# A change to a kernel

A Trainium2 kernel in raw Bass. Each change is traced through the code before it is run; then its result is given, and at the end why.

## The inputs

From the reference program:

~~~python
D_MODEL = 1024
BATCH = 1
SEQ = 256
DEPTH = 2
RET_HEADS = 4
RET_QK_DIM = 128
RET_V_DIM = 256
RET_CHUNK = 128
SB_HEADS = 8
SB_HEAD_DIM = 128
SB_BLOCK = 128
D_FF = 4 * D_MODEL
ROPE_BASE = 10000.0
NORM_EPS = 1e-6
GN_EPS = 1e-5
RET_QK = RET_HEADS * RET_QK_DIM
RET_V = RET_HEADS * RET_V_DIM
SB_W = SB_HEADS * SB_HEAD_DIM
IN_SIZES = (RET_QK, RET_QK, RET_V, RET_V, SB_W, SB_W, SB_W, D_MODEL, D_MODEL)
D_IN = RET_QK * 2 + RET_V * 2 + SB_W * 3 + D_MODEL * 2
DEPTH_2 = 1
D_MIX = D_MODEL
POOL_WINDOWS = (2, 4, 8, 16)
POOL_GROUPS = len(POOL_WINDOWS)
POOL_CH = 64
POOL_WIDTH = POOL_GROUPS * POOL_CH
MAX_WIN = max(POOL_WINDOWS)
HGRN_WIDTH = D_MIX - POOL_WIDTH
HGRN_HEAD_DIM = 128
HGRN_HEADS = HGRN_WIDTH // HGRN_HEAD_DIM
CHUNK = 64
D_FF_2 = 4 * D_MODEL
RMS_EPS = 1e-5
IN_WIDTH = POOL_WIDTH + 4 * HGRN_WIDTH
_drawn_inputs = setup_inputs
def setup_inputs(seed=0):
    out = dict(first_inputs(seed))
    for name, value in second_inputs(seed + 1).items():
        if name != "x":
            out[name + "_2"] = value
    return out
def setup_inputs(seed=0):
    import zlib
    import numpy as np
    out = dict(_drawn_inputs(seed))
    spreads = {}
    factors = {'hgrn_norm_g_2': 2.67}
    for name, (base, spread) in spreads.items():
        noise = np.random.default_rng([zlib.crc32(name.encode()), seed]).standard_normal(out[name].shape)
        drawn = base * np.exp(spread * noise) if base else spread * noise
        out[name] = __import__('jax').numpy.asarray(drawn.astype(out[name].dtype))
    for name, factor in factors.items():
        out[name] = (out[name] * factor).astype(out[name].dtype)
    return out
~~~

## The kernel

This version passes the check below. Parts that the changes do not touch are left out, as marked.

~~~python
import math
from contextlib import ExitStack
import numpy as np
import concourse.bass as bass
from concourse import mybir
F32 = mybir.dt.float32
F32R = mybir.dt.float32r
U32 = mybir.dt.uint32
U8 = mybir.dt.uint8
ALU = mybir.AluOpType
ACT = mybir.ActivationFunctionType
X_AXIS = mybir.AxisListType.X
P = 128
D = 1024
T = 256
# ... lines 16 to 19 left out
RET_H, SB_H, HG_H = 4, 8, 6
# ... lines 21 to 51 left out
    def count(self, more=0, per=1):
        v = self.fixed // per + more
        for reg, stride in self.terms:
            v = reg * (stride // per) + v
        return v
def constants():
# ... lines 58 to 70 left out
    before = (s < t).astype(f)
    mask = np.concatenate([before, np.ones((P, P), f), before], 1)
    mask = np.where(mask > 0, f(0.0), f(NEVER)).astype(f)
    later = (s > t).astype(f)
    square = np.stack([np.eye(P, dtype=f), np.full((P, P), 1.0 / T, f), later, np.ones((P, P), f)], 1)
    levels = np.zeros((P, TILES, MASKS), f)
    for n, m in enumerate(LEVELS[:MASKED]):
# ... lines 78 to 81 left out
    for g, w in enumerate(WINDOWS):
# ... lines 83 to 85 left out
def build(nc, x, w_in, p_ret, p_sb, w_out, w_up, w_down, g_mix, g_mlp, g_final, norm_mix_g_2, w_in_2, pool_w_2,
# ... lines 87 to 89 left out
    with ctx:
        SLAB = 207 * 1024
        slab = ctx.enter_context(nc.sbuf_tensor("slab", [P, SLAB], U8))
        ROW = 2048
        base = -(-slab_base(nc, SLAB) // ROW) * ROW
        at = [0]
        def place(name, shape, dtype, offset=None):
            size = int(np.prod(shape[1:])) * mybir.dt.size(dtype)
            if offset is None:
                offset = at[0]
                at[0] += -(-size // 32) * 32
            assert base + offset + size <= slab_base(nc, 0), name
            return nc.alloc_sbuf_tensor_at(name, shape, dtype, offset=base + offset)
        PIECE = 2048
        HALVES = slice(0, PIECE // 2), slice(PIECE // 2, PIECE)
        raw_at = at[0]
        raw = place("raw", [P, SLOTS, PIECE], F32)
        w_lo = place("w_lo", [P, SLOTS, PIECE], F32R, raw_at)
        w_hi = place("w_hi", [P, SLOTS, PIECE], F32R)
        xs = place("xs", [P, TILES, D], F32)
        hT = place("hT", [P, KT, 2 * T], F32R)
        gain = place("gain", [P, 2, D], F32)
        htok_at = at[0]
        htok = place("htok", [P, TILES, D], F32)
        gain_row_at = htok_at + D * 4
        carry = place("carry", [P, 2, 2, T], F32)
        gain_row = place("gain_row", [P, D], F32, gain_row_at)
        ones_row = place("ones_row", [P, P], F32, gain_row_at + D * 4)
        sumsq = place("sumsq", [P, 4], F32)
        wide_sums = place("wide_sums", [P, 4], F32)
        wide_scale = place("wide_scale", [P, 2], F32)
        row_sumsq = place("row_sumsq", [P, 2], F32)
        row_scale = place("row_scale", [P, 2], F32)
        row_bias = place("row_bias", [P, 2], F32)
        meansq = place("meansq", [P, 2], F32)
        rstd = place("rstd", [P, 2], F32)
        powers = place("powers", [P, 2], F32)
        rms_eps = place("rms_eps", [P, 1], F32)
        norm_eps = place("norm_eps", [P, 2], F32)
        gn_eps = place("gn_eps", [P, 1], F32)
        v_sums = place("v_sums", [P, 2 * TILES], F32)
# ... lines 131 to 137 stand in the diff
        pool_w = place("pool_w", [P, 2, P], F32)
        at[0] = -(-at[0] // ROW) * ROW
        mix_c_at = at[0]
        decay_c = place("decay_c", [P, RET_H, CAUSAL], F32)
        mask_c = place("mask_c", [P, CAUSAL], F32)
        at[0] = -(-at[0] // ROW) * ROW
        sb_at = at[0]
        sbqk = place("sbqk", [P, SB_H // 2, 4, T], F32)
        sbT = place("sbT", [P, SB_H, 2 * T], F32R, sb_at)
        sbv = place("sbv", [P, TILES, D], F32)
        ret_at = at[0]
        retqkv = place("retqkv", [P, RET_H, 4, T], F32)
        retT = place("retT", [P, RET_H * 2, 2 * T], F32R, ret_at)
        u_at = at[0]
        gr = place("gr", [P, KT, T], F32)
        squares_at = at[0]
        gates = place("gates", [P, 2, KT, T], F32)
        zs = place("zs", [P, 2, CAUSAL], F32, htok_at)
# ... lines 156 to 161 stand in the diff
        ry = place("ry", [P, 2, 2, T], F32)
        rest_hi = place("rest_hi", [P, 2, CAUSAL], F32R, at[0])
        rest_lo = place("rest_lo", [P, 2, CAUSAL], F32R, htok_at)
        rsq = place("rsq", [P, 2, T], F32)
        rrstd = place("rrstd", [P, T], F32)
        gtmp = (place("gtmp", [P, 2, T], F32), place("gtmp_odd", [P, 2, T], F32, logw_at))
        squares_at += 2 * 2 * T * 4
        squares = place("squares", [P, D], F32, squares_at)
        uT = place("uT", [P, 3, 2, 2 * T], F32R, u_at)
        us = place("us", [P, 2, T], F32, y_at)
        junk = place("junk", [P, 2, HALF], F32, y_at)
        usq = place("usq", [P, 2, T], F32, y_at + 2 * T * 4)
        wide = place("wide", [P, TILES, D], F32, squares_at)
        wide_sq = place("wide_sq", [P, TILES, D], F32, squares_at + TILES * D * 4)
        counts_c = place("counts_c", [P, 2, T], F32, htok_at)
        at[0] = mix_c_at
        hz = place("hz", [P, TILES, HG_H, P], F32)
        ho = place("ho", [P, HG_H, T], F32, mix_c_at)
        he_at = at[0]
        he = place("he", [P, TILES, HG_H, P], F32)
        hg = place("hg", [P, HG_H, T], F32, he_at)
        hk_at = at[0]
        hk = place("hk", [P, TILES, HG_H, P], F32)
        o_scale = place("o_scale", [P, HG_H, T], F32, hk_at)
        yT_at = at[0]
        k_ring = place("k_ring", [P, K_RING, TILES, HG_H, P], F32)
        yT = place("yT", [P, KT, 2 * T], F32R, yT_at)
        aside_raw = place("aside_raw", [P, PIECE], F32, yT_at)
        aside_lo = place("aside_lo", [P, PIECE], F32R, yT_at)
        aside_hi = place("aside_hi", [P, PIECE], F32R, yT_at + PIECE * 4)
        k_cross = place("k_cross", [P, HG_H, P], F32)
        hq_at = at[0]
        hq = place("hq", [P, TILES, HG_H, P], F32)
        o_square = place("o_square", [P, HG_H, T], F32, hq_at)
        qp = place("qp", [P, TILES, HG_H, P], F32)
        spans = [hz] + [place(f"span{m}", [P, TILES, HG_H, P // m], F32) for m in LEVELS[1:]]
        hv = place("hv", [P, TILES, HG_H * P], F32)
        st = place("st", [P, TILES, HG_H, P], F32)
        cross = place("cross", [P, HG_H, P], F32)
        htmp = place("htmp", [P, 2, T], F32)
        pads = place("pads", [P, 5, 2, PAD + T], F32)
        pmix = place("pmix", [P, 2, T], F32)
        LB_LOGIT, LB_EXP, LB, ONE_LESS, HNORM, PSCALE, LB_INV, LB_P = range(8)
        ps = ctx.enter_context(nc.psum_tensor("ps", [P, 8, HALF], F32))
        def sem(name):
            return ctx.enter_context(nc.semaphore(name))
        raw_in = [sem(f"raw_in{i}") for i in range(SLOTS)]
        hi_ready = sem("hi_ready")
        lo_ready = sem("lo_ready")
        piece_used = sem("piece_used")
        pair_act = sem("pair_act")
        pair_free = sem("pair_free")
        consts_in, decay_in, masks_in = sem("consts_in"), sem("decay_in"), sem("masks_in")
        x_in = [sem("x_in0"), sem("x_in1")]
        ident_in, row_in, row_spread, first_half = (sem(n) for n in ("ident_in", "row_in", "row_spread", "first_half"))
        gain_in = [sem("gain_in0"), sem("gain_in1")]
        small_set = sem("small_set")
        x_ready, row_gained = sem("x_ready"), sem("row_gained")
        sq_ready = sem("sq_ready")
        wide_ready, wide_sq_ready, wide_step = (sem(n) for n in ("wide_ready", "wide_sq_ready", "wide_step"))
        mean_ready = sem("mean_ready")
        rstd_ready, root_log, wide_bias, wide_log, wide_root = (
            sem(n) for n in ("rstd_ready", "root_log", "wide_bias", "wide_log", "wide_root"))
        h_ready = sem("h_ready")
        h_hi, h_lo, row_sq, row_mean, row_ready = (sem(n) for n in ("h_hi", "h_lo", "row_sq", "row_mean", "row_ready"))
        h_turned = sem("h_turned")
        out_full = sem("out_full")
        down_full = sem("down_full")
        z_full, z_masked, z_abs, sb_exp, softplus, log_beta, neg_log_rest = (
            sem(n) for n in ("z_full", "z_masked", "z_abs", "sb_exp", "softplus", "log_beta", "neg_log_rest"))
        after_full, log_weight, weight_exp, sb_out, sb_hi, sb_lo = (
            sem(n) for n in ("after_full", "log_weight", "weight_exp", "sb_out", "sb_hi", "sb_lo"))
        ret_summed, square_rounded = sem("ret_summed"), sem("square_rounded")
        rest_rounded, rest_split = sem("rest_rounded"), sem("rest_split")
        turned, rope_cos, rope_sin, rope_done = (sem(n) for n in ("turned", "rope_cos", "rope_sin", "rope_done"))
        v_summed, ret_scores, ret_decayed, ret_out, ret_squared, ret_var = (
            sem(n) for n in ("v_summed", "ret_scores", "ret_decayed", "ret_out", "ret_squared", "ret_var"))
        ret_log, ret_rstd, ret_normed, ret_gated, ret_hi, ret_lo = (
            sem(n) for n in ("ret_log", "ret_rstd", "ret_normed", "ret_gated", "ret_hi", "ret_lo"))
        gate_clamped, gate_exp, gate_soft, gate_max, gate_sig, gate_done = (
            sem(n) for n in ("gate_clamped", "gate_exp", "gate_soft", "gate_max", "gate_sig", "gate_done"))
        branch_a, branch_b, merged, merged_hi, merged_lo = (
            sem(n) for n in ("branch_a", "branch_b", "merged", "merged_hi", "merged_lo"))
        u_squared, u_hi, u_lo = (sem(n) for n in ("u_squared", "u_hi", "u_lo"))
        consts2_in, cols_in, pads_zero, pool_w_zero, pool_w_in = (
            sem(n) for n in ("consts2_in", "cols_in", "pads_zero", "pool_w_zero", "pool_w_in"))
        lb_step, pool_step, pool_full, pool_hi = (
            sem(n) for n in ("lb_step", "pool_step", "pool_full", "pool_hi"))
        f_clamped, f_exp, f_soft, f_sig, f_k, f_done, span_done = (
            sem(n) for n in ("f_clamped", "f_exp", "f_soft", "f_sig", "f_k", "f_done", "span_done"))
        silu_clamped, silu_exp, silu_soft, silu_sig, silu_done, g_scaled = (
            sem(n) for n in ("silu_clamped", "silu_exp", "silu_soft", "silu_sig", "silu_done", "g_scaled"))
        q_ready, k_even, k_odd, pairs_full, placed_dve, placed_act = (
            sem(n) for n in ("q_ready", "k_even", "k_odd", "pairs_full", "placed_dve", "placed_act"))
        o_full, o_copied, o_squared, o_mean, o_log, o_rstd, o_normed, o_gated, o_hi, y_lo = (
            sem(n) for n in ("o_full", "o_copied", "o_squared", "o_mean", "o_log", "o_rstd", "o_normed", "o_gated",
                             "o_hi", "y_lo"))
# ... lines 259 to 264 stand in the diff
                                           ("wout", 4))
                 for i in range(n)]
        MIXER[4:12] = [(name, i) for i in range(4) for name in ("sbq", "sbk")]
        assert len(MIXER) == MIX_PIECES
        def mixer_piece(k):
            return MIXER[k]
        def mixer_use(k):
            return sum(1 for name, i in MIXER[:k] if name not in ("sbv", "rv") or i % 2)
        def use_of(name, i, L):
            return Place(mixer_use(MIXER.index((name, i))), (L, LAYER_USES))
        BY_TILE = [(0, 0), (0, 1), (1, 0), (1, 1)]
        def token_bank(t, c):
            return 4 + 2 * t + c
        GATES = {"rg": 0, "ga": 4, "gb": 8, "psb": 12}
        GATE_OUT = [None] * 4 + [(0, i) for i in range(4)] + [(1, i) for i in range(4)]
        def gate_at(kind, i):
            return GATES[kind] + i
        def stages(k):
            todo = []
            for name, at_piece in (("sb_after", 9), ("sb_out", 11), ("sb_rest", 8), ("sb_logs", 7), ("sb_scores", 6)):
                for p in range(SB_H // 2):
                    if k == at_piece + 3 * p:
                        todo.append((name, p))
            if k in (18, 19):
                todo.append(("rotate", k - 18))
            for name, at_piece in (("ret_var", 26), ("ret_out", 24), ("ret_scores", 22)):
                for h in range(RET_H):
                    if k == at_piece + 2 * h:
                        todo.append((name, h))
            return todo
        def swapped(i):
            return gates[:, 0, 0:4, :] if i else ry[:, :, :, :].rearrange("p a e t -> p (a e) t")
        def ring_piece(k):
            assert k != 1
            return Place(DEPTH * LAYER_PIECES + k - (k > 1))
        def mixer2_piece(k):
            for name, n in (("f", 3), ("q", 3), ("pool", 1), ("v", 3), ("g", 3), ("wout", 4)):
                if k < n:
                    return name, k
# ... lines 304 to 317 left out
        def blocks(tile, m, later):
            start, to_other = (m, ROW_HEADS - m) if later else (0, ROW_HEADS + m)
            return strided(tile, start, (to_other, TILES), (2 * m, ROW_HEADS // (2 * m)), (1, m))
        def other(n, later):
            m = LEVELS[n]
            count = ROW_HEADS // m
            start, to_other = (1, count - 1) if later else (0, count + 1)
            v = strided(spans[n], start, (to_other, TILES), (2, count // 2), (1, 1))
            return v.to_broadcast([P, TILES, count // 2, m])
        def keys_from(n, later, half):
            m = LEVELS[n]
            if n:
                start, step = later * ROW_HEADS, m
            else:
                start, step = (ROW_HEADS, m - ROW_HEADS) if later else (0, ROW_HEADS + m)
            return strided(k_level(n), start + half * 2 * m, (4 * m, ROW_HEADS // (4 * m)), (step, 2), (1, m))
        def keys_to(n, later, half):
            m = LEVELS[n]
            start, step = (0, ROW_HEADS + m) if later == half else (ROW_HEADS, m - ROW_HEADS)
# ... lines 337 to 348 left out
        def _(sp):
# ... lines 350 to 361 left out
            def mlp_loads(piece, up, down, beside=None):
# ... lines 363 to 374 left out
                for j, source in enumerate((ups[14], ups[15], downs[13], downs[14], downs[15])):
# ... lines 376 to 385 left out
            sp.dma_start(sq_c[:, 0, :], square[:, 0]).then_inc(ident_in, 16)
            for L in range(DEPTH):
                for k in range(MIX_PIECES):
# ... lines 389 to 409 left out
                    if k == 3 and L == 0:
                        sp.dma_start(sq_c[:, 1:4, :], square[:, 1:4]).then_inc(masks_in, 16)
# ... lines 412 to 426 left out
                    if k == 16 and L == 1:
                        sp.wait_ge(pool_w_zero, 1)
                        for g in range(len(WINDOWS)):
                            lo = 64 * (g % 2)
                            sp.dma_start(pool_w[lo:lo + 64, g // 2, lo:lo + 64], pool_w_2[0, g]).then_inc(pool_w_in, 16)
# ... lines 432 to 459 left out
        def _(pe):
            def mm(o, lhsT, rhs, start, stop):
                return pe.matmul(o, lhsT, rhs, start=start, stop=stop)
# ... lines 463 to 466 left out
            def across(piece, use, moving):
# ... lines 468 to 470 left out
                for m in range(2):
                    for k in range(KT):
                        c = k * 256 + m * P
                        mm(ps[:, 2 * use.slot(2) + m, :], w_hi[:, s, c:c + P], moving[:, k, :], k == 0, False)
                pe.wait_ge(lo_ready, piece.count(1))
                for m in range(2):
                    for k in range(KT):
                        c = k * 256 + m * P
                        last = mm(ps[:, 2 * use.slot(2) + m, T:2 * T], w_lo[:, s, c:c + P], moving[:, k, 0:T], False,
                                  k == KT - 1)
                last.then_inc(piece_used, 1)
            def three(o, stationary, t, hi, lo, start, stop):
                a, b = stationary[:, t * P:(t + 1) * P], stationary[:, T + t * P:T + (t + 1) * P]
                mm(o, a, hi, start, False)
                mm(o, a, lo, False, False)
                return mm(o, b, hi, False, stop)
# ... lines 487 to 492 left out
            def hi_products(piece, use, t):
# ... lines 494 to 502 left out
                for m in range(2):
                    bank = ps[:, 2 * use.slot(2) + m, :].rearrange("p (s t) -> p s t", s=2)
                    for k in range(KT):
                        both = hT[:, k, :].rearrange("p (s t) -> p s t", s=2)
                        mm(bank[:, :, tokens], w[:, k * 256 + m * P:k * 256 + (m + 1) * P],
                           both[:, :, tokens], t == 0 and k == 0, False)
            def lo_products(piece, use):
# ... lines 510 to 515 left out
                for m in range(2):
                    bank = ps[:, 2 * use.slot(2) + m, T:2 * T]
                    for k in range(KT):
                        last = mm(bank, w[:, k * 256 + m * P:k * 256 + (m + 1) * P], hT[:, k, 0:T], False, k == KT - 1)
# ... lines 520 to 531 left out
            def down_products(piece, slot, t, c, first, last_one):
                hi, lo = split_ready(piece)
                for k in range(2):
                    w = slice(k * D + c * HALF, k * D + (c + 1) * HALF)
                    last = three(ps[:, 4 + 2 * t + c, :], uT[:, slot, k, :], t, hi[:, w], lo[:, w],
# ... lines 537 to 543 left out
            def mlp(n, stage, piece, use, then=None):
# ... lines 545 to 555 left out
                for t in range(TILES):
                    for j, slot in enumerate((1, 0, 2)):
# ... lines 558 to 568 left out
            def out_products(piece, i, t, moving):
                hi, lo = split_ready(piece)
                for k in range(4):
                    w = slice(k * HALF, (k + 1) * HALF)
                    last = three(ps[:, 4 + 2 * t + i % 2, :], moving[:, 4 * (i // 2) + k, :], t, hi[:, w], lo[:, w],
# ... lines 574 to 586 left out
            def causal(bank, lhs0, lhs1, rhs):
                mm(bank[:, 0:T], lhs0, rhs, True, True)
                return mm(bank[:, T:CAUSAL], lhs1, rhs[:, P:T], True, True)
            pe.wait_ge(small_set, 7)
            pe.wait_ge(row_in, 16)
            for c in range(2):
                mm(ps[:, 2 + c, :], ones_row[0:1, :], gain_row[0:1, c * HALF:(c + 1) * HALF], True, True).then_inc(row_spread, 1)
            pe.wait_ge(pool_w_zero, 1)
            for n in (2 * P, P):
                mm(ps[:, 1, 0:n], pool_w[:, 0, :], pool_w[:, :, :].rearrange("p b c -> p (b c)")[:, 0:n], True, True)
            pe.wait_ge(ident_in, 16)
            for L in range(DEPTH):
                mixer_norm = Place(0, (L, 2))
                if not L:
                    turn_tile(mixer_norm, 0, 0)
                    turn_tile(mixer_norm, 0, 1)
                    mm(ps[:, 1, 0:P], pool_w[:, 0, :], pool_w[:, 0, :], True, True)
                def stage(name, i):
                    pair, head = Place(i, (L, SB_H // 2)), Place(i, (L, RET_H))
# ... lines 606 to 610 left out
                        last.then_inc(z_full, 1)
                    elif name == "sb_after":
                        pe.wait_ge(rest_split, pair.count(1))
                        pe.wait_ge(square_rounded, 1)
                        if i:
                            pe.wait_ge(sb_lo, pair.count(0))
                        for j in range(2):
                            bank = ps[:, 6 + j, :]
                            hi, lo = rest_hi[:, j, :], rest_lo[:, j, :]
                            mm(bank[:, 0:CAUSAL], later, hi, True, False)
                            mm(bank[:, 0:CAUSAL], later, lo, False, False)
                            mm(bank[:, P:T], ones, hi[:, T:CAUSAL], False, False)
                            last = mm(bank[:, P:T], ones, lo[:, T:CAUSAL], False, True)
                        last.then_inc(after_full, 1)
                    elif name == "sb_out":
                        pe.wait_ge(weight_exp, pair.count(1))
                        pe.wait_ge(pair_free, use_of("sbv", 2 * (i // 2), L).count(3))
                        for j in range(2):
                            o = ps[:, 6, j * T:(j + 1) * T]
                            c = (2 * i + j) * P
                            mm(o, sbv[:, 0, c:c + P], wts[:, j, 0:T], True, False)
                            last = mm(o[:, P:T], sbv[:, 1, c:c + P], wts[:, j, T:CAUSAL], False, True)
                        last.then_inc(sb_out, 1)
                    elif name == "ret_scores":
                        pe.wait_ge(rope_done, Place(1, (L, 2)).count(1))
                        if i:
                            pe.wait_ge(ret_decayed, head.count(0))
                        k = retqkv[:, i, 1, :]
                        causal(ps[:, 4, :], k[:, 0:P], k[:, P:T], retqkv[:, i, 0, :]).then_inc(ret_scores, 1)
                    elif name == "ret_out":
                        pe.wait_ge(ret_decayed, head.count(1))
                        pe.wait_ge(ret_gated, head.count(0))
                        pe.wait_ge(ret_squared, head.count(0))
                        pe.wait_ge(pair_free, use_of("rv", 2 * (i // 2), L).count(3))
                        for e in range(2):
                            o = ps[:, 5, e * T:(e + 1) * T]
                            mm(o, retqkv[:, i, 2, e * P:(e + 1) * P], rs[:, 0:T], True, False)
                            last = mm(o[:, P:T], retqkv[:, i, 3, e * P:(e + 1) * P], rs[:, T:CAUSAL], False, True)
                        last.then_inc(ret_out, 1)
# ... lines 650 to 657 stand in the diff
                    use = Place(mixer_use(k), (L, LAYER_USES))
                    if kind in ("sbv", "rv"):
                        def products(j, t, half):
                            hi, lo = split_ready(piece + j)
                            row = i % 2 + j
                            for kk in (2 * half, 2 * half + 1):
                                w = slice(kk * HALF, (kk + 1) * HALF)
                                last = three(ps[:, 2 * use.slot(2) + t, :], hT[:, 4 * row + kk, :], t, hi[:, w], lo[:, w],
                                             row == 0 and kk == 0, row == 1 and kk == 3)
                            return last
                        def first_tile(j, between=None):
                            s, o = (piece + j).slot(SLOTS), ps[:, 2 * use.slot(2), :]
                            pe.wait_ge(h_hi, at_start + 1 + j)
                            for kk in range(4):
                                pe.wait_ge(hi_ready, (piece + j).count(0) * 2 + 1 + kk // 2)
                                mm(o, hT[:, 4 * j + kk, 0:P], w_hi[:, s, kk * HALF:(kk + 1) * HALF], (j, kk) == (0, 0), False)
                            pe.wait_ge(h_lo, at_start + 1 + j)
                            for kk in range(4):
                                mm(o, hT[:, 4 * j + kk, T:T + P], w_hi[:, s, kk * HALF:(kk + 1) * HALF], False, False)
                            if between:
                                between()
                            pe.wait_ge(lo_ready, (piece + j).count(1))
                            for kk in range(4):
                                mm(o, hT[:, 4 * j + kk, 0:P], w_lo[:, s, kk * HALF:(kk + 1) * HALF], False, (j, kk) == (1, 3))
                        if i % 2 == 0:
                            pe.wait_ge(pair_free, use.count(1))
                        if k == 0:
                            at_start = mixer_norm.count(0) * 4
                            def turn_second():
                                turn_tile(mixer_norm, 1, 0)
                                turn_tile(mixer_norm, 1, 1)
                            first_tile(0)
                            first_tile(1, turn_second)
                            pe.wait_ge(h_lo, at_start + 3)
                            products(0, 1, 0)
                            products(0, 1, 1).then_inc(piece_used, 1)
                            pe.wait_ge(h_lo, at_start + 4)
                            products(1, 1, 0)
# ... lines 696 to 724 left out
            def joined(piece, use, between):
                hi, lo = split_ready(piece)
                pe.wait_ge(pair_free, use.count(1))
                for m in range(2):
                    o = ps[:, 2 * use.slot(2) + m, 0:T]
                    for k in range(KT):
                        c = k * 256 + m * P
                        mm(o, hi[:, c:c + P], hT[:, k, 0:T], k == 0, False)
                        mm(o, hi[:, c:c + P], hT[:, k, T:2 * T], False, False)
                        last = mm(o, lo[:, c:c + P], hT[:, k, 0:T], False, k == KT - 1)
# ... lines 735 to 737 left out
            def pairs(kind, i):
                if kind == "diag":
                    pe.wait_ge(f_k, 2 * (i + 1))
                    pe.wait_ge(silu_done, i + 1)
                    for j in range(4):
                        h, t = 2 * i + j // 2, j % 2
                        last = mm(ps[:, 4 + i, j * P:(j + 1) * P], hk[:, t, h, :], hq[:, t, h, :], True, True)
                elif kind == "level":
# ... lines 746 to 754 left out
                    for h in range(HG_H if i else 0):
                        last = mm(o[:, h * P:(h + 1) * P].rearrange("p (t b m) -> p t b m", t=TILES, m=m),
                                  k_level(i)[:, 0, h, :], later_queries(i, h), True, True)
                    for j in range(0 if i else HG_H * TILES):
                        h, t = j // TILES, j % TILES
                        queries = qp[:, t, h, :].rearrange("p (b two) -> p b two", two=2)[:, :, 1 - t]
                        last = mm(o[:, j * CHUNK:(j + 1) * CHUNK], hk[:, t, h, :], queries, True, True)
                elif kind == "cross":
# ... lines 763 to 767 left out
                    for h in range(HG_H):
                        last = mm(o[:, h * P:(h + 1) * P], k_cross[:, h, :], qp[:, 1, h, :], True, True)
                last.then_inc(pairs_full, 1)
            def slot(n):
                for kind, i in PAIR_SLOTS.get(n, ()):
                    if kind == "out":
                        pe.wait_ge(placed_act, CROSS - MASKED + 1)
                        for r in range(DIAGS):
                            for j in range(2):
                                h = 2 * r + j
                                o, c = ps[:, 4 + r, j * T:(j + 1) * T], slice(h * P, (h + 1) * P)
                                mm(o[:, 0:P], hv[:, 0, c], st[:, 0, h, :], True, True)
                                mm(o[:, P:T], hv[:, 0, c], cross[:, h, :], True, False)
                                last = mm(o[:, P:T], hv[:, 1, c], st[:, 1, h, :], False, True)
                            last.then_inc(o_full, 1)
                    elif kind == "mean":
                        pe.wait_ge(pool_step, 9)
                        pe.wait_ge(pool_w_in, 16 * len(WINDOWS))
                        for b in range(2):
                            last = mm(ps[:, 7, b * T:(b + 1) * T], pool_w[:, b, :], pmix[:, b, :], True, True)
                        last.then_inc(pool_full, 1)
                        for r in range(DIAGS):
                            pe.wait_ge(o_copied, r + 1)
                            pe.wait_ge(o_squared, r + 1)
                            mm(ps[:, 4 + r, :], mean_w, o_square[:, 2 * r:2 * r + 2, :], True, True).then_inc(o_mean, 1)
                    else:
                        pairs(kind, i)
            for k in range(MIX2_PIECES):
                kind, i = mixer2_piece(k)
                piece, use = k != 1 and ring_piece(k), Place(use0 + k)
                if kind == "v":
                    hi, lo = split_ready(piece)
                    pe.wait_ge(pair_free, use.count(1))
                    for t in range(TILES):
                        if t == 1:
                            slot(2 * k)
                        for kk in range(KT):
                            w = slice(kk * 256, (kk + 1) * 256)
                            last = three(ps[:, 2 * use.slot(2) + t, 0:256], hT[:, kk, :], t, hi[:, w], lo[:, w],
# ... lines 807 to 820 left out
        def _(act):
# ... lines 822 to 895 left out
            for L in range(DEPTH):
# ... lines 897 to 920 left out
                def stage(name, i):
                    pair, head = Place(i, (L, SB_H // 2)), Place(i, (L, RET_H))
# ... lines 923 to 937 left out
                    elif name == "ret_out":
                        act.wait_ge(ret_out, head.count(1))
                        act.activation(rsq[:, :, :], ps[:, 5, :].rearrange("p (e t) -> p e t", e=2),
                                       ACT.Square).then_inc(ret_squared, 1)
                    elif name == "ret_var":
                        act.wait_ge(ret_var, head.count(1))
                        act.activation(rrstd[:, :], ps[:, 7, 0:T], ACT.Ln, bias=gn_eps[:, 0:1]).then_inc(ret_log, 1)
                        act.wait_ge(ret_log, head.count(1))
# ... lines 946 to 1073 left out
            def put(n):
# ... lines 1075 to 1083 left out
                for t in range(TILES):
                    for b in range(CHUNK // m):
                        rows, later = (slice(2 * m * b + m * n, 2 * m * b + m * n + m) for n in (t, 1 - t))
                        last = act.activation(st[rows, t, :, later], o[rows, :, t, m * b:m * (b + 1)], ACT.Copy)
# ... lines 1088 to 1167 left out
        def _(pool):
# ... lines 1169 to 1184 left out
            pool.memset(gn_eps[:, :], GN_EPS).then_inc(small_set, 1)
            pool.memset(norm_eps[:, 0:1], NORM_EPS).then_inc(small_set, 1)
            pool.memset(norm_eps[:, 1:2], RMS_EPS).then_inc(small_set, 1)
            pool.memset(ones_row[0:1, :], 1.0).then_inc(small_set, 1)
            pool.wait_ge(small_set, 7)
            pool.sem_inc(piece_used, SLOTS)
            pool.sem_inc(pair_free, 2)
            pool.sem_inc(h_ready, 8)
            pool.sem_inc(gain_in[0], 16)
            pool.sem_inc(row_gained, 4)
            pool.sem_inc(mean_ready, 2)
            for L in range(DEPTH):
                if L:
                    means(Place(L), NORM_EPS)
                else:
                    for t in range(TILES):
                        pool.wait_ge(x_in[t], 16)
                        pool.sem_inc(x_ready, 2)
                for k in range(MIX_PIECES):
                    kind, i = mixer_piece(k)
                    if k == 20 and L == 1:
                        lbs = [hcol[:, r, :] for r in (LB_LOGIT, LB_EXP, LB, ONE_LESS)]
                        pool.wait_ge(cols_in, 64)
                        pool.tensor_tensor(lbs[1], lbs[0], lbs[0], ALU.subtract).then_inc(lb_step, 1)
                        pool.wait_ge(lb_step, 3)
                        pool.tensor_tensor(hcol[:, LB_P, :], lbs[1], hcol[:, LB_INV, :], ALU.mult).then_inc(lb_step, 1)
                        pool.wait_ge(lb_step, 4)
                        pool.tensor_tensor(lbs[2], hcol[:, LB_P, :], hcol[:, LB_P, :], ALU.subtract).then_inc(lb_step, 1)
                        pool.wait_ge(lb_step, 5)
                        pool.tensor_scalar(lbs[3], lbs[2], -1.0, 1.0, ALU.mult, ALU.add).then_inc(lb_step, 1)
                    done = gate_at(kind, i) - 1 if kind in GATES else -1
                    if 0 <= done < RET_H:
                        pool.wait_ge(gate_sig, Place(done, (L, 12)).count(1))
                        g = gr[:, 2 * done:2 * done + 2, :]
                        pool.tensor_tensor(g, g, gtmp[done % 2][:, :, :], ALU.mult).then_inc(gate_done, 1)
                    for name, i in stages(k):
                        pair = Place(i, (L, SB_H // 2))
                        if name == "ret_out":
# ... lines 1223 to 1228 stand in the diff
                            v = retqkv[:, :, i, :]
                            pool.tensor_tensor(v, v, rope_c[:, 0:1, :].to_broadcast([P, RET_H, T]),
                                               ALU.mult).then_inc(rope_cos, 1)
                mlp(Place(0, (L, 1)), norm_eps[:, 0:1])
            first = DEPTH * LAYER_PIECES
            for t in range(TILES):
                c = slice(t, t + 1)
                pool.wait_ge(sq_ready, 8 + 2 * t + 1)
                pool.tensor_scalar(row_bias[:, c], sumsq[:, 2 * t:2 * t + 1], NORM_EPS, RMS_EPS,
                                   ALU.add, ALU.mult).then_inc(wide_step, 1)
                pool.wait_ge(wide_sq_ready, 2 * t + 1)
                pool.wait_ge(wide_step, 2 * t + 1)
                pool.tensor_tensor(row_bias[:, c], row_bias[:, c], wide_sums[:, 2 * t:2 * t + 1],
                                   ALU.add).then_inc(wide_step, 1)
                pool.wait_ge(sq_ready, 8 + 2 * (t + 1))
                pool.tensor_scalar(meansq[:, c], sumsq[:, 2 * t:2 * t + 1], sumsq[:, 2 * t + 1:2 * t + 2], NORM_EPS,
                                   ALU.add, ALU.add).then_inc(mean_ready, 1)
                pool.wait_ge(mean_ready, 4 + (t + 1))
                pool.tensor_tensor(rstd[:, c], meansq[:, c], powers[:, 0:1], ALU.pow).then_inc(rstd_ready, 1)
            pool.wait_ge(wide_sq_ready, 4)
            pool.memset(pads[:, :, :, 0:PAD], 0.0).then_inc(pads_zero, 1)
            mlp(Place(2), norm_eps[:, 1:2])
            means(Place(3), RMS_EPS)
        @block.vector
        def _(dve):
            def convert(piece, halves=(0, 1)):
                s = piece.slot(SLOTS)
                for n in halves:
                    half = HALVES[n]
                    dve.wait_ge(hi_ready, piece.count(0) * 2 + (n + 1))
                    last = dve.tensor_tensor(w_lo[:, s, half], raw[:, s, half], w_hi[:, s, half].bitcast(F32),
                                             ALU.subtract)
                if n:
                    last.then_inc(lo_ready, 1)
            def split_lo(o, hi, value):
                return dve.tensor_tensor(o, value, hi.bitcast(F32), ALU.subtract)
            def add_cross(use, o):
                dve.wait_ge(pair_act, use.count(1))
# ... lines 1267 to 1295 left out
            def mlp(n, h, stage, piece, use, more, aside=False):
# ... lines 1297 to 1343 left out
                if aside:
                    dve.wait_ge(aside_hi_ready, 1)
                    for half in HALVES:
                        last = dve.tensor_tensor(aside_lo[:, half], aside_raw[:, half], aside_hi[:, half].bitcast(F32),
                                                 ALU.subtract)
# ... lines 1349 to 1354 left out
            for L in range(DEPTH):
# ... lines 1356 to 1390 left out
                def stage(name, i):
                    pair, head = Place(i, (L, SB_H // 2)), Place(i, (L, RET_H))
# ... lines 1393 to 1400 left out
                    elif name == "sb_logs":
# ... lines 1402 to 1404 left out
                        dve.scalar_tensor_tensor(out=logw[:, :, :], in0=zs[:, :, :], scalar=0.0, in1=soft[:, :, :],
                                                 op0=ALU.min, op1=ALU.subtract).then_inc(log_beta, 1)
# ... lines 1407 to 1412 left out
                    elif name == "sb_after":
                        dve.wait_ge(after_full, pair.count(1))
                        dve.tensor_tensor(logw[:, :, :], logw[:, :, :], ps[:, 6:8, 0:CAUSAL],
                                          ALU.subtract).then_inc(log_weight, 1)
# ... lines 1417 to 1429 left out
                    elif name == "ret_scores":
                        dve.wait_ge(ret_scores, head.count(1))
                        dve.wait_ge(decay_in, 16)
                        dve.tensor_tensor(rs[:, :], ps[:, 4, 0:CAUSAL], decay_c[:, i, :], ALU.mult).then_inc(ret_decayed, 1)
                    elif name == "ret_out":
                        dve.wait_ge(ret_squared, head.count(1))
                        dve.wait_ge(gate_done, head.count(1))
                        dve.tensor_tensor(ry[:, i % 2, :, :], ps[:, 5, :].rearrange("p (e t) -> p e t", e=2),
                                          gr[:, 2 * i:2 * i + 2, :], ALU.mult).then_inc(ret_gated, 1)
                    elif name == "ret_var":
                        y = ry[:, i % 2, :, :]
                        dve.wait_ge(ret_rstd, head.count(1))
                        dve.wait_ge(ret_gated, head.count(1))
                        dve.tensor_tensor(y, y, rrstd[:, :].unsqueeze(1).to_broadcast([P, 2, T]), ALU.mult).then_inc(ret_normed, 1)
                        dve.wait_ge(ret_normed, head.count(1))
                        dve.tensor_copy(retT[:, 2 * i:2 * i + 2, 0:T], y).then_inc(ret_hi, 1)
                        dve.wait_ge(ret_hi, head.count(1))
# ... lines 1447 to 1455 left out
                for k in range(MIX_PIECES):
# ... lines 1457 to 1491 left out
                        elif kind == "psb" or i == 0:
                            dve.wait_ge(branch_b, Place((i - 1) % 4, (L, 4)).count(1))
                        else:
                            dve.wait_ge(merged_lo, Place(i - 1, (L, 4)).count(1))
                        if kind == "psb" and i == 3:
                            dve.wait_ge(gate_sig, Place(11, (L, 12)).count(1))
                        branch = gtmp[0][:, :, :]
                        add_cross(use, branch)
                        rows = slice(2 * i, 2 * i + 2)
                        part = Place(i, (L, 4))
                        dve.wait_ge(pair_free, use.count(3))
                        if kind == "psb":
                            dve.tensor_tensor(gates[:, 1, rows, :], gates[:, 1, rows, :], branch,
                                              ALU.mult).then_inc(branch_b, 1)
                        else:
                            dve.tensor_tensor(branch, gates[:, 0, rows, :], branch,
                                              ALU.mult).then_inc(branch_a, 1)
                            dve.wait_ge(branch_a, part.count(1))
                            dve.tensor_tensor(branch, gates[:, 1, rows, :], branch,
                                              ALU.add).then_inc(merged, 1)
                            dve.wait_ge(merged, part.count(1))
                            dve.tensor_copy(hT[:, rows, 0:T], branch).then_inc(merged_hi, 1)
                            dve.wait_ge(merged_hi, part.count(1))
                            split_lo(hT[:, rows, T:2 * T], hT[:, rows, 0:T], branch).then_inc(merged_lo, 1)
                    if kind in ("rg", "ga", "gb"):
                        n = gate_at(kind, i)
                        dve.wait_ge(pair_free, use.count(3))
                        if n >= 2:
                            dve.wait_ge(gate_sig, Place(n - 2, (L, 12)).count(1))
                        if 2 <= n < 6:
                            dve.wait_ge(gate_done, Place(n - 2, (L, RET_H)).count(1))
                        dve.tensor_scalar(gtmp[n % 2][:, :, :], gate_in(n), GATE_FLOOR, None, ALU.max).then_inc(gate_clamped, 1)
                        if n:
                            gate_larger(n - 1)
                    if k < MIX_PIECES - 2:
                        convert(piece + AHEAD)
                    if k == 20 and L == 1:
                        dve.wait_ge(lb_step, 2)
# ... lines 1530 to 1536 stand in the diff
                    Place(MIX_USES, (L, LAYER_USES)), True, L == 1)
            first, use0 = DEPTH * LAYER_PIECES, DEPTH * LAYER_USES
            dve.wait_ge(gain_in[0], 3 * 16)
            def wide_sum(t, c):
                q = quarter(t, c)
                down_sum(Place(3), Place(3), Place(1), Place(first - MLP_PIECES), t, c)
                dve.wait_ge(x_ready, 4 * 4 + (2 * t + c + 1))
                dve.tensor_tensor(wide[:, t, q], xs[:, t, q], gain[:, 0, q], ALU.mult).then_inc(wide_ready, 1)
            def wide_gained(t, c):
                q = quarter(t, c)
                dve.wait_ge(wide_ready, 2 * t + c + 1)
                dve.wait_ge(gain_in[1], 3 * 16)
                dve.tensor_tensor(htok[:, t, q], wide[:, t, q], gain[:, 1, q], ALU.mult).then_inc(row_gained, 1)
            def wide_rows(t):
                dve.wait_ge(wide_root, t + 1)
                for c in range(2):
                    q = quarter(t, c)
                    dve.wait_ge(row_gained, 8 + (2 * t + c + 1))
                    dve.tensor_scalar(htok[:, t, q], htok[:, t, q], wide_scale[:, t:t + 1], None,
                                      ALU.mult).then_inc(h_ready, 1)
            wide_sum(0, 0)
            wide_sum(0, 1)
            wide_gained(0, 0)
            wide_gained(0, 1)
            wide_rows(0)
            turned_lo(Place(4), 0, 0)
            turned_lo(Place(4), 0, 1)
            wide_sum(1, 0)
            wide_sum(1, 1)
            wide_gained(1, 0)
            wide_gained(1, 1)
            wide_rows(1)
            turned_lo(Place(4), 1, 0, -1)
            turned_lo(Place(4), 1, 1, -1)
            convert(ring_piece(2))
            def forget_in(i, use):
                z = hz[:, :, 2 * i:2 * i + 2, :]
                if i < 2:
# ... lines 1575 to 1676 left out
            def pool_means():
# ... lines 1678 to 1683 left out
                dve.tensor_tensor(pmix[:, :, :], pmix[:, :, :], pads[:, 0, :, PAD:],
                                  ALU.subtract).then_inc(pool_step, 1)
# ... lines 1686 to 1702 left out
            for k in range(MIX2_PIECES):
# ... lines 1704 to 1771 left out
                if k == 11:
                    dve.wait_ge(pool_hi, 2)
                    for b in range(2):
                        dve.scalar_tensor_tensor(out=yT[:, b, T:2 * T], in0=ps[:, 7, b * T:(b + 1) * T],
                                                 scalar=hcol[:, PSCALE, b:b + 1], in1=yT[:, b, 0:T].bitcast(F32),
                                                 op0=ALU.mult, op1=ALU.subtract).then_inc(y_lo, 1)
# ... lines 1778 to 1813 left out
~~~

## The check

Each version is built for the chip and then run in the instruction-level simulator with its race detector on. The run must end, and the outputs must be finite and agree with the reference within bounds. A version can fail by a data race, a semaphore race, a deadlock, NaN or inf, wrong values, a read of memory that it has not written, or a refusal by the build. The simulator fills memory that was never written with NaN and refuses most reads of bytes that still belong to an earlier tile. The race detector takes semaphore waits and drains, with what follows from them, as order. Queue order serves between TensorE's matmuls and transposes, except in the row-tile case below; on another engine it does not order a compute instruction's write after an earlier compute instruction's read, whatever the distance. It also counts as data races, when nothing orders them, two engines on one PSUM bank and 32-partition quadrant, reads included; two matmuls from different row tiles of one tiling mode into one bank and quadrant; and two Pool instructions in which different Q7 cores both read or both write the same 16 partitions, the cores being counted from each operand's start partition. A wait on an engine's compute instruction covers its earlier compute instructions. Most reads of SBUF or PSUM bytes last written under another tensor's name are refused, padding included.

## Change 1, to the kernel above

~~~diff
--- before.py
+++ after.py
@@ -131,7 +131,7 @@
         sq_r = place("sq_r", [P, 4, P], F32R, at[0])
         sq_c = place("sq_c", [P, 4, P], F32)
         ident, mean_w = (sq_c[:, i, :] for i in (0, 1))
-        later, ones = sq_r[:, 2, :], sq_r[:, 3, :]
+        mean_r, later, ones = (sq_r[:, i, :] for i in (1, 2, 3))
         rope_c = place("rope_c", [P, 2, T], F32)
         levels_c = place("levels_c", [P, TILES, MASKS], F32)
         hcol = place("hcol", [P, 8, HG_H], F32)
@@ -156,6 +156,7 @@
         soft = place("soft", [P, 2, CAUSAL], F32, htok_at + 2 * CAUSAL * 4)
         logw_at = at[0]
         logw = place("logw", [P, 2, CAUSAL], F32)
+        var_hi, var_lo = (place(f"var_{n}", [P, T], F32R, at[0] + i * T * 4) for i, n in enumerate(("hi", "lo")))
         wts = place("wts", [P, 2, CAUSAL], F32)
         rs = place("rs", [P, CAUSAL], F32)
         y_at = at[0]
@@ -259,6 +260,7 @@
         aside_in, aside_hi_ready, aside_lo_ready, aside_used = (
             sem(n) for n in ("aside_in", "aside_hi_ready", "aside_lo_ready", "aside_used"))
         last_row, out_sent = sem("last_row"), sem("out_sent")
+        var_rounded, var_split = sem("var_rounded"), sem("var_split")
         block = ctx.enter_context(nc.Block())
         MIXER = [(name, i) for name, n in (("sbv", 4), ("sbq", 4), ("sbk", 4), ("rq", 2), ("rk", 2),
                                            ("rv", 4), ("rg", 4), ("ga", 4), ("gb", 4), ("psb", 4), ("pret", 4),
@@ -650,8 +652,10 @@
                     elif name == "ret_var":
                         if i == 0:
                             pe.wait_ge(sb_lo, Place(3, (L, 4)).count(1))
-                        pe.wait_ge(ret_summed, head.count(1))
-                        mm(ps[:, 7, 0:T], mean_w, rsq[:, 0, :], True, True).then_inc(ret_var, 1)
+                        pe.wait_ge(var_split, head.count(1))
+                        pe.wait_ge(square_rounded, 1)
+                        mm(ps[:, 7, 0:T], mean_r, var_hi[:, :], True, False)
+                        mm(ps[:, 7, 0:T], mean_r, var_lo[:, :], False, True).then_inc(ret_var, 1)
                 for k in range(MIX_PIECES):
                     kind, i = mixer_piece(k)
                     piece = Place(k, (L, LAYER_PIECES))
@@ -1223,6 +1227,13 @@
                             head = Place(i, (L, RET_H))
                             pool.wait_ge(ret_squared, head.count(1))
                             pool.tensor_tensor(rsq[:, 0, :], rsq[:, 0, :], rsq[:, 1, :], ALU.add).then_inc(ret_summed, 1)
+                            pool.wait_ge(ret_summed, head.count(1))
+                            if i:
+                                pool.wait_ge(ret_var, head.count(0))
+                            pool.tensor_copy(var_hi[:, :], rsq[:, 0, :]).then_inc(var_rounded, 1)
+                            pool.wait_ge(var_rounded, head.count(1))
+                            pool.tensor_tensor(var_lo[:, :], rsq[:, 0, :], var_hi[:, :].bitcast(F32),
+                                               ALU.subtract).then_inc(var_split, 1)
                         elif name == "rotate":
                             pool.wait_ge(turned, Place(i, (L, 2)).count(1))
                             pool.wait_ge(consts_in, 16)
@@ -1530,7 +1541,7 @@
                         dve.reciprocal(hcol[:, LB_INV, :], hcol[:, LB_EXP, :]).then_inc(lb_step, 1)
                     if k == 5 and not L:
                         dve.wait_ge(masks_in, 32)
-                        dve.tensor_copy(sq_r[:, 2:4, :], sq_c[:, 2:4, :]).then_inc(square_rounded, 1)
+                        dve.tensor_copy(sq_r[:, 1:4, :], sq_c[:, 1:4, :]).then_inc(square_rounded, 1)
                     for s in stages(k):
                         stage(*s)
                 mlp(Place(1, (L, 2)), Place(1, (L, 2)), Place(0, (L, 1)), Place(MIX_PIECES, (L, LAYER_PIECES)),
~~~

### Trace

1. The hunks, in order.
 - `mean_r, later, ones = (sq_r[:, i, :] for i in (1, 2, 3))` adds a view of block 1 of `sq_r`. `later` and `ones` keep blocks 2 and 3.
 - `var_hi, var_lo` are two F32R tensors of [128, 256], 1024 bytes per partition each, at the offset of `wts`. `at[0]` does not advance.
 - Semaphores `var_rounded` and `var_split` are added.
 - PE `ret_var` waits on `var_split` and `square_rounded`, then runs two matmuls into `ps[:, 7, 0:T]`.
 - Pool `ret_out` adds a copy into `var_hi` and a subtract into `var_lo`.
 - The DVE rounding copy widens from blocks 2:4 to blocks 1:4 of `sq_c` and `sq_r`.

2. Placement of the variance halves. With CAUSAL = 384 (T plus P, from `rhs[:, P:T]` and the `[T:CAUSAL]` slices), `wts` takes 2*384*4 = 3072 bytes. `var_hi` is bytes 0..1023 and `var_lo` is bytes 1024..2047 of it. Neither reaches `rs`. Total space does not grow.

3. Does Pool write `var_hi` while PE still reads `wts`? `sb_out` stands at k = 11, 14, 17, 20, and `ret_out` at 24, 26, 28, 30. Pool's first write follows `pool.wait_ge(ret_squared, head.count(1))`. That increment comes from ACT after `act.wait_ge(ret_out, head.count(1))`, and the PE increment behind it comes after all four `sb_out` stages on the same queue. A wait on an engine's compute instruction covers its earlier compute instructions, so the last `wts` read is complete. The writer of `wts` is covered too, since PE waited on `weight_exp` before those reads. Closed.

4. Does layer 1 overwrite `var_hi` or `var_lo` too early? The printed PE wait `weight_exp` shows `wts` being filled before each `sb_out`, with the filling lines left out. ACT in layer 0, head 3, runs `act.wait_ge(ret_var, head.count(1))`, value 4, so any later ACT write follows the last matmul read. PE in turn waited for Pool's `var_split`. If ACT fills `wts`, this orders both; the filling engine is not printed, and no fault is shown here.

5. Other overlap: `wide_sq` starts at `squares_at` (original) + 4096 + 8192 = 12288 and ends at 20480. `gates` ends at 16384 and `logw` at 19456, so `wide_sq` covers the first 1024 bytes of `wts`, which are `var_hi`. It belongs to the phase after both layers, far behind the last `ret_var`, whose completion ACT awaits. Its own writing lines are left out. PE never reads `var_hi` there, so no stale-name read arises from the new tensors.

6. Pool loop by hand. Head 0, layer 0: `ret_squared` >= 1, add gives `ret_summed` = 1, wait 1, copy gives `var_rounded` = 1, wait 1, subtract gives `var_split` = 1. The two waits order each same-engine read after its write. Head 1: `ret_var` >= 1 before overwriting `var_hi`. Head 3: `ret_var` >= 3. Layer 1, head 0 has no such wait, but `ret_squared` >= 5 follows ACT's wait for `ret_var` >= 4. Each semaphore has one incrementing engine. Closed.

7. Can this deadlock? At k = 26 `stages` gives `ret_var` 0 before `ret_out` 1. PE `ret_var` 0 needs `var_split` >= 1, which Pool produces at k = 24 from head 0 alone. Pool head 1 then needs `ret_var` >= 1, already reachable. Middle trip, k = 28: PE needs `var_split` >= 2, and Pool head 1 depends only on head 0's `ret_var` and ACT's square of head 1. No cycle. `square_rounded` is given at k = 5.

8. Is `rsq` overwritten while Pool's new subtract reads it? ACT writes the next `rsq` in `ret_out` 1 after its own `ret_var` 0 stage at the same k. That stage waits on `ret_var` >= 1, hence on `var_split` >= 1, hence on the subtract. Closed.

9. Bank 7: ACT reads `ps[:, 7, 0:T]` in `Ln`. PE's next pair waits on `var_split` 2, which follows ACT's square of head 1, issued after ACT waited on `ret_log` 1. The first matmul has start True and the second False on the same columns, so it accumulates as the Trainium skill's PSUM page describes. Both operands are F32R. Pool touches SBUF only.

10. Is `mean_r` right in value? Block 1 holds 1/256, a power of two, so rounding keeps it. hi + lo then carries the sum of squares nearly in full. The first read waits for `square_rounded`, and the copy waits for `masks_in` >= 32. Closed.

11. Who reads the bytes that the wider copy now writes? `sq_r = place("sq_r", [P, 4, P], F32R, at[0])` passes the offset explicitly, so `at[0]` does not move. The next line, `sq_c = place("sq_c", [P, 4, P], F32)`, therefore takes the same offset. The two tensors are one region, with block 1 at bytes 512..1023 in both. Before the change the copy touched blocks 2 and 3 only, so blocks 0 and 1 stayed last written as `sq_c` by DMA.

12. After the change block 1 is last written under the name `sq_r`. Is it still read as `sq_c`? `ident, mean_w = (sq_c[:, i, :] for i in (0, 1))` is unchanged, so `mean_w` is `sq_c[:, 1, :]`. `ret_var` no longer uses it. In the second mixer the `"mean"` slot still issues `mm(ps[:, 4 + r, :], mean_w, o_square[:, 2 * r:2 * r + 2, :], True, True)` for each r in DIAGS.

13. Could `sq_c[:, 1, :]` be refilled first? The printed load is `sp.dma_start(sq_c[:, 1:4, :], square[:, 1:4])` under `if k == 3 and L == 0`. It runs once, and the DVE copy waits on `masks_in` behind it. No printed line rewrites block 1 afterwards. `ident` in block 0 is outside 1:4 and stays valid. Thus the `"mean"` matmul reads 512 bytes per partition last written under another tensor's name, which the check refuses although the value 1/256 is unchanged.

14. Weighing. The variance path itself looks sound in ordering, values and space. The fault lies in the in-place rounding of block 1, met with certainty on every schedule once PE reaches the second mixer's `"mean"` slot. No earlier fault was found. The forecast is a refused read of bytes holding another tensor's data, at the matmul with `mean_w`.

Verdict before the run: it reads memory that it has not written, or goes out of bounds (chance of passing: 4 in 100).

### Result

The version read memory that it had not written, or went out of bounds.

~~~text
RuntimeError: Attempt to read data for sbuf tensor sq_c_73 (id: 31) accessed memory that's potentially conflicting with
  - sq_r_72 (line 102, 
~~~

## Trying a fix

Steps 11 to 13 found it: `sq_c_73` (id 31) is the tensor being read through `mean_w`, and `sq_r_72` the conflicting name. The entry for `sq_r_72` is cut after "line 102,". A repair must let `mean_w` read block 1 under its last writer's name.

~~~diff
--- before.py
+++ after.py
@@ -131,6 +131,7 @@
         sq_r = place("sq_r", [P, 4, P], F32R, at[0])
         sq_c = place("sq_c", [P, 4, P], F32)
-        ident, mean_w = (sq_c[:, i, :] for i in (0, 1))
+        ident = sq_c[:, 0, :]
         mean_r, later, ones = (sq_r[:, i, :] for i in (1, 2, 3))
+        mean_w = mean_r.bitcast(F32)
         rope_c = place("rope_c", [P, 2, T], F32)
         levels_c = place("levels_c", [P, TILES, MASKS], F32)
~~~

`mean_w` now names `sq_r`, so the `"mean"` matmul reads block 1 under its last writer's name, as F32 and with 1/256 unchanged. PE waited on `square_rounded` long before. No space, semaphore or count changes. The remaining risks are a left-out use of `mean_w` before the rounding, a bitcast stationary operand that the build refuses, and a fault that the refused read hid. None shows in the printed lines. Chance of passing: 90 in 100.

The patched version passed the check.

The run confirms that the check accepts block 1 read through `mean_r.bitcast(F32)`; it does not name the refused instruction, and the patched version was not run on a chip. The patch keeps the whole change and gives up no overlap, but the program reads the same bytes as before, so it only quiets the check. Keeping the rounded block on separate bytes would also meet the rule, since block 1 of `sq_c` would then stay last written as `sq_c`.

## Why change 1 failed

The deciding rule is the check's: most reads of SBUF or PSUM bytes last written under another tensor's name are refused, and the matmul's read of `mean_w` is such a read. In the kernel before the change the rounding copy covered only blocks 2:4, so block 1 stayed the DMA's `sq_c` data when the "mean" slot read it.

On a chip (not run) the bytes would still hold 1/256, a power of two that rounding should leave unchanged. PE waits on `square_rounded` long before the "mean" slot, so by the code only the checker objects.

The trace in hindsight. Steps 11 to 13 decided it, and they hold: shared offset, widened copy, `mean_w` still read as `sq_c`. The recount agrees: `wts` 3072 bytes, `wide_sq` from 12288 to 20480 against `wts` from 19456, `ret_squared` 5 at layer 1's head 0. The result confirms the refused name pair, though not the reading instruction. Step 4 left the engine filling `wts` open, and steps 5 and 13 leaned on left-out lines; the patched version keeps `var_hi` and `var_lo` in `wts`, so its simulator pass found no fault there.

To carry over. When an in-place rounding copy between two overlaid tensors is widened, list every remaining view under the old name of the newly covered blocks, and check whether any is read after the copy before its bytes are written again under the old name, even if the value does not change.
